# A change to a kernel

A Trainium2 kernel in raw Bass. Each change is traced through the code before it is run; then its result is given, and at the end why.

## The inputs

From the reference program:

~~~python
D_MODEL = 2048
BATCH = 1
SEQ = 256
DEPTH = 1
ATT_HEAD_DIM = 128
ATT_HEADS_PER_GROUP = 8
DILATION_GROUPS = ((128, 1), (512, 4), (2048, 16))
N_ATT_GROUPS = len(DILATION_GROUPS)
ATT_GROUP_WIDTH = ATT_HEADS_PER_GROUP * ATT_HEAD_DIM
ROPE_DIM = ATT_HEAD_DIM // 4
ROPE_THETA = 500000.0
ATT_BLOCK = 128
RET_HEADS = 8
RET_QK_DIM = D_MODEL // 16
RET_V_DIM = 2 * RET_QK_DIM
RET_CHUNK = 128
RET_ROT_BASE = 10000.0
N_EXPERT_GROUPS = 4
EXPERTS_PER_GROUP = 8
N_EXPERTS = N_EXPERT_GROUPS * EXPERTS_PER_GROUP
TOP_K = 2
EXPERT_HIDDEN = D_MODEL // 4
MOE_BLOCK = 128
ALPHA = (2.0 * DEPTH) ** 0.25
BETA = (8.0 * DEPTH) ** -0.25
LN_EPS = 1e-5
NEG_INF = -1e30
IN_SPLITS = (N_ATT_GROUPS * ATT_GROUP_WIDTH,) * 3 + (RET_HEADS * RET_QK_DIM,) * 2 + (RET_HEADS * RET_V_DIM,) * 2 + (D_MODEL,) * 2
IN_WIDTH = sum(IN_SPLITS)
kernel_name = "hybrid_dilated_attn_retention_hmoe_deepnorm"
_drawn_inputs = setup_inputs
def setup_inputs(seed: int = 0) -> dict:
    key = jax.random.key(seed)
    ks = jax.random.split(key, 17)
    f32 = jnp.float32
    L, D = DEPTH, D_MODEL
    nrm = lambda k, shape, scale: jax.random.normal(k, shape, f32) * scale
    return {
        "x": nrm(ks[0], (BATCH, SEQ, D), 1.0),
        "positions": jnp.broadcast_to(jnp.arange(SEQ, dtype=jnp.int32), (BATCH, SEQ)),
        "w_in": nrm(ks[1], (L, D, IN_WIDTH), D ** -0.5),
        "w_branch_attn": nrm(ks[2], (L, ATT_GROUP_WIDTH, D), ATT_GROUP_WIDTH ** -0.5),
        "w_branch_ret": nrm(ks[3], (L, RET_HEADS * RET_V_DIM, D), (RET_HEADS * RET_V_DIM) ** -0.5),
        "w_out": nrm(ks[4], (L, D, D), BETA * D ** -0.5),
        "ln1_scale": 1.0 + nrm(ks[5], (L, D), 0.02),
        "ln1_bias": nrm(ks[6], (L, D), 0.02),
        "w_group_router": nrm(ks[7], (L, D, N_EXPERT_GROUPS), D ** -0.5),
        "b_group_router": nrm(ks[8], (L, N_EXPERT_GROUPS), 0.01),
        "w_expert_router": nrm(ks[9], (L, N_EXPERT_GROUPS, D, EXPERTS_PER_GROUP), D ** -0.5),
        "b_expert_router": nrm(ks[10], (L, N_EXPERT_GROUPS, EXPERTS_PER_GROUP), 0.01),
        "w_expert_gate": nrm(ks[11], (L, N_EXPERTS, D, EXPERT_HIDDEN), D ** -0.5),
        "w_expert_up": nrm(ks[12], (L, N_EXPERTS, D, EXPERT_HIDDEN), D ** -0.5),
        "w_expert_down": nrm(ks[13], (L, N_EXPERTS, EXPERT_HIDDEN, D), BETA * EXPERT_HIDDEN ** -0.5),
        "ln2_scale": 1.0 + nrm(ks[14], (L, D), 0.02),
        "ln2_bias": nrm(ks[15], (L, D), 0.02),
    }
def setup_inputs(seed=0):
    import zlib
    import numpy as np
    out = dict(_drawn_inputs(seed))
    spreads = {}
    factors = {'b_group_router': 18.636, 'b_expert_router': 8.0, 'ln2_scale': 7.768, 'ln2_bias': 7.664}
    for name, (base, spread) in spreads.items():
        noise = np.random.default_rng([zlib.crc32(name.encode()), seed]).standard_normal(out[name].shape)
        drawn = base * np.exp(spread * noise) if base else spread * noise
        out[name] = __import__('jax').numpy.asarray(drawn.astype(out[name].dtype))
    for name, factor in factors.items():
        out[name] = (out[name] * factor).astype(out[name].dtype)
    return out
~~~

## The kernel

This version passes the check below. Parts that the changes do not touch are left out, as marked.

~~~python
import math
from contextlib import ExitStack
import numpy as np
import concourse.bass as bass
from concourse import mybir
F32 = mybir.dt.float32
F32R = mybir.dt.float32r
I32 = mybir.dt.int32
ALU = mybir.AluOpType
ACT = mybir.ActivationFunctionType
AX_X = mybir.AxisListType.X
P = 128
SEQ = 256
TOK = SEQ // P
D = 2048
KD = D // P
CH = 512
DH = 128
GROUPS = ((128, 1), (512, 4), (2048, 16))
NG = len(GROUPS)
HEADS = 8
HH = HEADS // 2
# ... lines 23 to 25 left out
AW = HEADS * DH
RW = HEADS * RV
NE, NGRP, EPG = 32, 4, 8
HID = 512
KH = HID // P
ROWS = 64
ASSIGN = SEQ * 2
MORE = ASSIGN // ROWS
ALPHA = 2.0 ** 0.25
# ... lines 35 to 43 left out
CHUNKS = (
    [("qa", g, Q_A + AW * g, CH) for g in range(NG)]
    + [("ka", g, K_A + AW * g, CH) for g in range(NG)]
    + [("va", g, V_A + AW * g, CH) for g in range(NG)]
    + [("qr", 0, Q_R, CH), ("kr", 0, K_R, CH)]
    + [("vr", i, V_R + CH * i, 2 * CH) for i in range(2)]
# ... lines 50 to 52 left out
NC = len(CHUNKS)
KT = 2
TPC = KD // KT
TILES = NC * TPC
RING = 4
ROTS = [c for c in range(NC) if CHUNKS[c][0] in ("qa", "ka", "qr", "kr")]
GRS = [c for c in range(NC) if CHUNKS[c][0] == "gr"]
NATS = sorted(ROTS + GRS)
# ... lines 61 to 68 stand in the diff
NT = len(TURNS)
BR_TILES = (AW + RW) // P // KT
BR = 4 * BR_TILES
OUT = 4 * TPC
# ... lines 73 to 82 stand in the diff
NI = ROT_A + ROT_R
# ... lines 84 to 87 left out
C_MASK = C_KS + 2 * TOK * HH
# ... lines 89 to 100 left out
    col = C_MASK
# ... lines 102 to 115 left out
    for half in range(2):
# ... lines 117 to 131 left out
def build(nc, x, positions, w_in, w_branch_attn, w_branch_ret, w_out, ln1_scale, ln1_bias,
# ... lines 133 to 136 left out
    def at(name, kb, shape, dtype=F32):
        return nc.alloc_sbuf_tensor_at(name, [P, *shape], dtype, offset=base + int(kb * KB) // 32 * 32)
# ... lines 139 to 141 left out
    XH = at("XH", 0, [KD, SEQ], F32R)
    XL = at("XL", 16, [KD, SEQ], F32R)
# ... lines 144 to 154 left out
    OT = at("OT", 156, [HEADS, SEQ])
    RT = at("RT", 164, [2 * HEADS, SEQ])
    NAT = at("NAT", 180, [TOK, CH])
# ... lines 158 to 163 left out
    ON = at("ON", 203.2, [TOK, DH])
# ... lines 165 to 171 left out
    RS = at("RS", 206.85, [TOK])
    EPS = at("EPS", 207.75, [TOK])
    BST = at("BST", 206.9, [TOK, 6])
    MV = at("MV", 206.95, [TOK, 2])
# ... lines 176 to 185 left out
    RH = at("RH", 0, [2 * HEADS, SEQ], F32R)
    RL = at("RL", 16, [2 * HEADS, SEQ], F32R)
    OH = at("OH", 132, [HEADS, SEQ], F32R)
    OL = at("OL", 140, [HEADS, SEQ], F32R)
    MT = at("MT", 164, [KD, SEQ])
    MH = at("MH", 0, [KD, SEQ], F32R)
# ... lines 192 to 198 stand in the diff
    XT = at("XT", 0, [KD, ASSIGN + ROWS])
    RC = at("RC", 196, [R_END])
    WR = at("WR", 199.75, [KD, NGRP + NE])
    LSB = at("LSB", 202.05, [2, KD])
    BR_B = at("BR_B", 202.2, [NGRP + NE])
    SEL = at("SEL", 72, [TOK, ASSIGN], F32R)
# ... lines 205 to 233 left out
    LATER = at("LATER", 78, [2, TOK, NE])
    AC = small("AC", [TOK, NE])
    CUM = small("CUM", [TOK, NE])
# ... lines 237 to 248 left out
    ITAB = small("ITAB", [2 * MORE + 1 + NE], I32)
    XE = at("XE", 36, [KD, ROWS])
    TG = at("TG", 40, [HID])
    SG = at("SG", 42, [HID])
    HB = at("HB", 44, [HID])
# ... lines 254 to 260 left out
    DIAG = at("DIAG", 68, [2, 2 * TOK, P])
# ... lines 262 to 272 left out
    PS = ctx.enter_context(nc.psum_tensor("PS", [P, 8, CH], F32))
# ... lines 274 to 276 left out
    def sem(name):
        return ctx.enter_context(nc.semaphore(name))
    raw_landed = [sem(f"raw_landed{i}") for i in range(RING)]
    hi_done, lo_done, tile_used = sem("hi_done"), sem("lo_done"), sem("tile_used")
    sums_read = sem("sums_read")
    x_landed = [sem(f"x_landed{q}") for q in range(4)]
    pos_landed, c_landed, m_landed = sem("pos_landed"), sem("c_landed"), sem("m_landed")
    x_turned, x_high, x_low, red_done, trig_done = (sem("x_turned"), sem("x_high"), sem("x_low"),
                                                    sem("red_done"), sem("trig_done"))
    nat_ready, rotated, g_used = sem("nat_ready"), sem("rotated"), sem("g_used")
    turned, turn_read = sem("turned"), sem("turn_read")
# ... lines 288 to 290 left out
    r_scored, r_masked, r_done, r_stats, r_rstd, r_norm, r_turned, r_read = (
        sem("r_scored"), sem("r_masked"), sem("r_done"), sem("r_stats"), sem("r_rstd"),
        sem("r_norm"), sem("r_turned"), sem("r_read"))
    b_high, b_low, m_ready, m_turned, m_read = (sem("b_high"), sem("b_low"), sem("m_ready"),
                                                sem("m_turned"), sem("m_read"))
    y_read, xc_landed, z_done = sem("y_read"), sem("xc_landed"), sem("z_done")
    m_high, m_low = sem("m_high"), sem("m_low")
    rc_landed, wr_landed, ln_stats, ln_rstd, nmr_ready, zn_dve, zn_act = (
        sem("rc_landed"), sem("wr_landed"), sem("ln_stats"), sem("ln_rstd"), sem("nmr_ready"),
        sem("zn_dve"), sem("zn_act"))
# ... lines 301 to 303 left out
    placed, counts_read, diag_ready, row_sums, row_read = (sem("placed"), sem("counts_read"),
                                                           sem("diag_ready"), sem("row_sums"),
                                                           sem("row_read"))
    g_max, g_exp, v_diff, v_exp, assigned, counted, val_ready, row_done, table_ready = (
# ... lines 308 to 314 stand in the diff
    y_act, y_dve, g_ready, spread, added = (sem("y_act"), sem("y_dve"), sem("g_ready"),
                                            sem("spread"), sem("added"))
    s1_landed, s2_landed, scaled, c_stats, c_rstd, rows_done, stored = (
        sem("s1_landed"), sem("s2_landed"), sem("scaled"), sem("c_stats"), sem("c_rstd"),
        sem("rows_done"), sem("stored"))
    x_rows = x.rearrange("b (t p) d -> p (b t) d", p=P)
    out_rows = out.rearrange("b (t p) d -> p (b t) d", p=P)
    w_in_k = w_in.rearrange("l (k p) n -> p (l k) n", p=P)
# ... lines 323 to 331 stand in the diff
        eng.wait_ge(lo_done, tile + 1)
        eng.dma_start(RAW[:, i % RING], src).then_inc(raw_landed[i % RING], 16)
# ... lines 334 to 337 left out
    def split_low(dve, tile, i):
        dve.wait_ge(hi_done, tile + 1)
        dve.tensor_tensor(WL[:, i % RING], RAW[:, i % RING], WH[:, i % RING].bitcast(F32),
                          ALU.subtract).then_inc(lo_done, 1)
    def multiply_tile(pe, tile, i, high, low, k0, bank, first, last):
        pe.wait_ge(lo_done, tile + RING + 1)
        for j in range(KT):
            for t in range(TOK):
                hs, ls = (s[:, k0 + j, t * P:(t + 1) * P] for s in (high, low))
                wh, wl = WH[:, i % RING, j], WL[:, i % RING, j]
                end = last and j == KT - 1
                pe.matmul(PS[:, bank + t], hs, wh, start=first and j == 0, stop=False)
                pe.matmul(PS[:, bank + t], hs, wl, start=False, stop=False)
                mm = pe.matmul(PS[:, bank + t], ls, wh, start=False, stop=end)
        mm.then_inc(tile_used, 1)
        return mm
    block = ctx.enter_context(nc.Block())
    @block.sync
    def _(sp):
        def load_x(q):
# ... lines 358 to 371 stand in the diff
                                         allow_slow_non_contiguous=True).then_inc(pos_landed, 16)
# ... lines 373 to 426 stand in the diff
        with sp.Fori(1, NE) as e:
            load_expert(e, e)
        sp.wait_ge(xt_sums, KD)
# ... lines 430 to 433 left out
        with sp.If(n_more > 0):
            with sp.Fori(0, MORE) as i:
                with sp.If(i < n_more):
                    expert = sp.value_load(ITAB[0:1, bass.ds(i, 1)], min_val=0, max_val=NE - 1)
                    load_expert(i + NE, expert)
        for n in range(2 * TOK):
            sp.wait_ge(rows_done, n + 1)
            t, c0 = n // 2, (n % 2) * 2 * CH
            sp.dma_start(out_rows[:, t, c0:c0 + 2 * CH], Z[:, t, c0:c0 + 2 * CH]).then_inc(stored, 16)
        sp.wait_ge(stored, 16 * 2 * TOK)
# ... lines 444 to 450 stand in the diff
                pe.wait_ge(x_landed[b // 2], 16)
            if b >= X_BANKS:
                pe.wait_ge(x_low, b - X_BANKS + 1)
            for k in (2 * b, 2 * b + 1):
                for t in range(TOK):
                    c0 = (k % 2) * SEQ + t * P
                    mm = pe.transpose(PS[:, 2 + b % X_BANKS, c0:c0 + P], XN[:, t, k * P:(k + 1) * P], ident)
            mm.then_inc(x_turned, 1)
        turn_x(0)
        turn_x(1)
        def chunk_read(half, c):
            if c in NATS:
                pe.wait_ge(nat_ready, half * len(NATS) + NATS.index(c) + 1)
            else:
                pe.wait_ge(sums_read, half * NP + PLAIN.index(c) + 2)
# ... lines 466 to 536 left out
        for half in range(2):
# ... lines 538 to 552 stand in the diff
                    if p == ATT_AT[h] + 5:
# ... lines 554 to 561 left out
                        ret_turn(half, h)
# ... lines 563 to 569 stand in the diff
                pe.wait_ge(m_read, TOK * (j - 1) + t + 1)
            for b in range(4):
# ... lines 572 to 589 stand in the diff
                        turn_merged(j, t)
        for n in range(OUT):
# ... lines 592 to 598 left out
            if j == 0:
# ... lines 600 to 611 stand in the diff
                mm = pe.matmul(PS[64 * j:64 * j + NR, 0, 0:SEQ], WR[:, 2 * b + j], X1T[:, 2 * b + j],
# ... lines 613 to 624 stand in the diff
        logits_of(6)
# ... lines 626 to 641 left out
        def sort_rows(k):
# ... lines 643 to 647 left out
            for t in range(TOK):
                if k == 0:
# ... lines 650 to 683 stand in the diff
                for n in range(2):
                    pe.wait_ge(added, item * 4 + (2 * t + n + 1))
# ... lines 686 to 693 left out
        for c in range(9):
# ... lines 695 to 703 stand in the diff
                    pe.wait_ge(row_read, 1)
                pe.matmul(PS[:, 1], ones, DIAG[:, c - 5].rearrange("p a n -> p (a n)"), start=True,
                          stop=True).then_inc(row_sums, 1)
            if c == 7:
# ... lines 708 to 711 left out
                pe.matmul(PS[0:1, 1, 2 * MORE:2 * MORE + 1], VAL[:, 2:3], rid[:, 0:1], start=True,
                          stop=True).then_inc(row_done, 1)
# ... lines 714 to 721 stand in the diff
            expert(e)
# ... lines 723 to 729 left out
    def _(act):
        act.sem_inc(tile_used, RING)
        act.sem_inc(sums_read, 1)
        act.sem_inc(turn_read, 1)
        def high_x(b):
# ... lines 735 to 746 stand in the diff
                    act.wait_ge(turned, half * NT + turn_index("chunk", before[-1], 1) + 1)
                elif before:
                    act.wait_ge(g_used, half * len(GRS) + GRS.index(before[-1]) + 1)
                if kind == "gr":
                    act.activation(TH[:], src, ACT.Tanh, scale=0.5)
                act.activation(NAT[:], src, ACT.Copy).then_inc(nat_ready, 1)
            elif kind == "va":
                act.activation(VA[:, g], src, ACT.Copy).then_inc(sums_read, 1)
            elif kind == "vr":
                act.activation(VR[:, g], src, ACT.Copy).then_inc(sums_read, 1)
            else:
                dst = GT[:, half:half + 1, g // 2, :, (g % 2) * CH:(g % 2 + 1) * CH]
                act.activation(dst.rearrange("p o t n -> p (o t) n"), src, ACT.Tanh,
                               scale=0.5).then_inc(sums_read, 1)
# ... lines 761 to 777 left out
        def att_pt(half, h):
            act.wait_ge(p_turned, half * HH + h + 1)
            act.activation(PT[:, NG * P:KEYS], PS[:, S1:S2 + 1].rearrange("p b n -> p (b n)")[:, 0:NG * SEQ],
                           ACT.Copy).then_inc(pt_act, 1)
        def ret_read(half, h):
# ... lines 783 to 793 stand in the diff
                for n, (q, kind, a, t) in enumerate(TURNS):
                    if p == q + LAG:
# ... lines 796 to 799 left out
                for h in range(HH):
                    if p == ATT_AT[h] + LAG:
                        att_exp(half, h)
                    if p == ATT_AT[h] + 5 + LAG:
# ... lines 804 to 847 stand in the diff
                mm = act.activation(X1T[:, k], PS[:, b, (k % 2) * SEQ:(k % 2 + 1) * SEQ], ACT.Identity,
                                    bias=LSB[:, 1, k:k + 1], scale=LSB[:, 0, k:k + 1])
# ... lines 850 to 861 left out
        for k in range(KD):
            act.wait_ge(xt_sums, k + 1)
            if k == 6:
                act.wait_ge(scaled, 1)
# ... lines 866 to 877 stand in the diff
                               scale=WROW[:, 0:1]).then_inc(y_act, 1)
# ... lines 879 to 881 left out
        with act.If(n_more > 0):
            with act.Fori(0, MORE) as i:
                with act.If(i < n_more):
                    expert(i + NE)
    @block.vector
# ... lines 887 to 892 stand in the diff
                dve.drain()
# ... lines 894 to 924 left out
        def low_x(b):
            dve.wait_ge(x_high, b + 1)
# ... lines 927 to 935 stand in the diff
            cos, sin, n = (COS_A, SIN_A, ROT_A) if kind in ("qa", "ka") else (COS_R, SIN_R, ROT_R)
            nat = NAT[:].rearrange("p t (h d) -> p t h d", h=HH)
            tmp = TH[:].rearrange("p t (h d) -> p t h d", h=HH)
            def rows(tab, a, b):
# ... lines 940 to 943 left out
            dve.tensor_tensor(nat[:, :, :, 0:2 * n], nat[:, :, :, 0:2 * n], rows(cos, 0, 2 * n), ALU.mult)
# ... lines 945 to 956 stand in the diff
# ... lines 957 to 984 left out
        def ret_norm(half, h):
# ... lines 986 to 993 left out
            for t in range(TOK):
                dve.tensor_scalar(RN[:, t], PS[:, S1, t * RV:(t + 1) * RV], MV[:, t, 0:1], RSTD[:, t:t + 1],
                                  ALU.subtract, ALU.mult)
            dve.drain()
# ... lines 998 to 1008 stand in the diff
                    tables()
# ... lines 1010 to 1015 stand in the diff
                    if p == ATT_AT[h] + 5 + LAG:
# ... lines 1017 to 1019 left out
                    if p == RET_AT[h] + LAG:
# ... lines 1021 to 1069 stand in the diff
        residual(3)
        dve.drain()
        dve.memset(NHF[:], -0.5)
        for t in range(TOK):
            last = dve.bn_aggr(MV1[:, t], BS1[:, t].rearrange("p j s -> p (j s)"))
# ... lines 1075 to 1077 left out
        for j in range(4):
            cols = slice(j * CH, (j + 1) * CH)
# ... lines 1080 to 1086 stand in the diff
                last = dve.tensor_scalar(X1T[:, k], PS[:, b, (k % 2) * SEQ:(k % 2 + 1) * SEQ],
                                         LSB[:, 0, k:k + 1], LSB[:, 1, k:k + 1], ALU.mult, ALU.add)
            last.then_inc(x1_dve, 1)
# ... lines 1090 to 1238 left out
        for f, rows in enumerate((YPR, WTR)):
# ... lines 1240 to 1246 left out
        def expert(item, first=False):
# ... lines 1248 to 1270 left out
        def add_rows(item, tiles=range(TOK)):
# ... lines 1272 to 1277 left out
        expert(0, first=True)
# ... lines 1279 to 1306 left out
    def _(pool):
# ... lines 1308 to 1314 left out
        for half in range(2):
# ... lines 1316 to 1322 left out
        pool.wait_ge(xt_stored, KD)
# ... lines 1324 to 1337 stand in the diff
    ctx.close()
# ... lines 1339 to 1357 left out
~~~

## The check

Each version is built for the chip and then run in the instruction-level simulator with its race detector on. The run must end, and the outputs must be finite and agree with the reference within bounds. A version can fail by a data race, a semaphore race, a deadlock, NaN or inf, wrong values, a read of memory that it has not written, or a refusal by the build. The simulator fills memory that was never written with NaN and refuses most reads of bytes that still belong to an earlier tile.

## Change 1, to the kernel above

~~~diff
--- before.py
+++ after.py
@@ -61,8 +61,10 @@
 PLAIN = [c for c in range(NC) if c not in NATS]
 NP = len(PLAIN)
 LAG = 2
+def pair(half, c):
+    return 2 * ((half * NC + c) % 2)
 READ = {c: TPC * c + TPC - 1 + LAG for c in range(NC)}
-ATT_AT = [65, 84, 97, 110]
+ATT_AT = [65, 86, 98, 110]
 RET_AT = [121 + 6 * h for h in range(HH)]
 TURNS = sorted([(READ[c] + 3 + 3 * t, "chunk", c, t) for c in ROTS for t in range(TOK)]
                + [(ATT_AT[h] + 13, "head", h, 0) for h in range(HH)])
@@ -73,10 +75,29 @@
 T2 = 2 * TILES
 T3 = T2 + BR
 T4 = T3 + OUT
+NA = AW // P // KT
+def branch_tile(n):
+    j, i = divmod(n, BR_TILES)
+    if j < 3:
+        return (j, True, i) if i < NA else (j, False, i - NA)
+    return (j, False, i) if i < BR_TILES - NA else (j, True, i - BR_TILES + NA)
+A_END = [BR_TILES * j + NA - 1 for j in range(3)] + [BR - 1]
+R_END_AT = [BR_TILES * (j + 1) - 1 for j in range(3)] + [BR - 1 - NA]
+M_PAIRS = {-1: 0, 0: 1, 1: 2, 2: 3, 3: 4, 4: 5, 7: 6, 8: 7}
+M_READ = {6: 0, 7: 1}
+def out_pair(j):
+    return 2 * ((j + 1) % 2)
+KQ = 8
+UNITS = 6
+GU = 4
+KB2 = KH // (UNITS - GU)
+QS = KD // KQ
+WR_LOADS = QS * (1 + NGRP) + 4
 X_BANKS = 6
-ANGLES_AT, TRIG_AT, TABLES_AT = (2, 3, 4), 5, 6
-EARLY_AT = (20, 25, 30)
-EARLY_SLOTS = (4, 5, 9)
+X_AFTER = ((0,), (1,), (2, 3), (4, 5), (6, 7))
+ANGLES_AT, TRIG_AT, TABLES_AT = (4, 5, 6), 7, 8
+EARLY = {14: 1, 26: 2}
+LATE = {10: 0, 13: 3, 16: 4, 19: 5}
 KEYS = NG * P + NG * SEQ
 C_ID = 0
 C_INV = C_ID + P
@@ -192,7 +213,7 @@
     ML = at("ML", 16, [KD, SEQ], F32R)
     Z = at("Z", 180, [TOK, D])
     XC = at("XC", 176, [TOK, CH])
-    W = at("W", 80, [12, 4 * CH])
+    W = at("W", 80, [UNITS, 8 * CH])
     X1T = at("X1T", 0, [KD, SEQ])
     ZH = at("ZH", 36, [TOK, D], F32R)
     ZL = at("ZL", 52, [TOK, D], F32R)
@@ -308,7 +329,7 @@
         sem("g_max"), sem("g_exp"), sem("v_diff"), sem("v_exp"), sem("assigned"), sem("counted"),
         sem("val_ready"), sem("row_done"), sem("table_ready"))
     sel_ready, xt_sums, xt_stored, pad_done = sem("sel_ready"), sem("xt_sums"), sem("xt_stored"), sem("pad_done")
-    w_landed = [sem(f"w_landed{c}") for c in range(12)]
+    w_landed = [sem(f"w_landed{c}") for c in range(UNITS)]
     w_used, xe_ready, tanh_done, h_ready, h_turned, ht_ready = (
         sem("w_used"), sem("xe_ready"), sem("tanh_done"), sem("h_ready"),
         sem("h_turned"), sem("ht_ready"))
@@ -323,9 +344,11 @@
     w_a_k = w_branch_attn.rearrange("l (k p) n -> p (l k) n", p=P)
     w_r_k = w_branch_ret.rearrange("l (k p) n -> p (l k) n", p=P)
     w_o_k = w_out.rearrange("l (k p) n -> p (l k) n", p=P)
-    gate_w = w_expert_gate.rearrange("l e (k p) h -> p (l e) k h", p=P)
-    up_w = w_expert_up.rearrange("l e (k p) h -> p (l e) k h", p=P)
-    down_w = w_expert_down.rearrange("l e (k p) d -> p (l e) k d", p=P)
+    gate_w = w_expert_gate.rearrange("l e (j p k) h -> p (l e) j (k h)", p=P, k=KQ)
+    up_w = w_expert_up.rearrange("l e (j p k) h -> p (l e) j (k h)", p=P, k=KQ)
+    down_w = w_expert_down.rearrange("l e (p u b) d -> p (l e) u (b d)", u=UNITS - GU, b=KB2)
+    def channels(row, k):
+        return row.rearrange("p (j c k) -> p j k c", j=QS, k=KQ)[:, k // KQ, k % KQ]
     def turn_index(kind, a, t=0):
         return next(n for n, (_, kd, b, u) in enumerate(TURNS) if (kd, b, u) == (kind, a, t))
     def load_tile(eng, tile, i, src):
@@ -358,14 +381,13 @@
             sp.dma_start(XN[:, :, q * CH:(q + 1) * CH], x_rows[:, :, q * CH:(q + 1) * CH]).then_inc(x_landed[q], 16)
         sp.sem_inc(lo_done, RING)
         sp.dma_start(CST[:, 0:C_FIRST], consts[:, 0:C_FIRST]).then_inc(c_landed, 16)
-        load_x(0)
         for half in range(2):
             for c, (_, _, col, step) in enumerate(CHUNKS):
                 for i in range(TPC):
                     load_tile(sp, half * TILES + c * TPC + i, i,
                               w_in_k[:, KT * i:KT * i + KT, half * step + col:half * step + col + CH])
                     if half == 0 and c == 0:
-                        if i in (1, 2, 3):
+                        if i < 4:
                             load_x(i)
                         if i == 3:
                             sp.dma_start(POSI[:], positions.rearrange("b (t p) -> p (b t)", p=P),
@@ -373,54 +395,56 @@
                         if i == 5:
                             sp.dma_start(CST[:, C_FIRST:C_END], consts[:, C_FIRST:C_END]).then_inc(m_landed, 16)
         def load_slot(item, expert, c):
-            sp.wait_ge(w_used, item * 12 + c + 1)
-            if c < 8:
-                slot = W[:, c].rearrange("p (m k h) -> p m k h", m=2, k=KT)
-                for m, src in enumerate((gate_w, up_w)):
-                    sp.dma_start(slot[:, m], src[:, bass.ds(expert, 1), KT * c:KT * c + KT, :]
-                                 .rearrange("p e k h -> p (e k) h")).then_inc(w_landed[c], 16)
+            sp.wait_ge(w_used, item * UNITS + c + 1)
+            if c < GU:
+                src = (gate_w, up_w)[c % 2]
+                sp.dma_start(W[:, c], src[:, bass.ds(expert, 1), c // 2, :]
+                             .rearrange("p e n -> p (e n)")).then_inc(w_landed[c], 16)
             else:
-                sp.dma_start(W[:, c], down_w[:, bass.ds(expert, 1), c - 8, :]
+                sp.dma_start(W[:, c], down_w[:, bass.ds(expert, 1), c - GU, :]
                              .rearrange("p e d -> p (e d)")).then_inc(w_landed[c], 16)
         def load_expert(item, expert):
-            for c in range(12):
+            for c in range(UNITS):
                 load_slot(item, expert, c)
         for n in range(BR):
-            j, i = divmod(n, BR_TILES)
-            src, k = (w_a_k, i) if i < AW // P // KT else (w_r_k, i - AW // P // KT)
-            load_tile(sp, T2 + n, n, src[:, KT * k:KT * k + KT, j * CH:(j + 1) * CH])
-            if n == 20:
-                sp.wait_ge(b_low, 3 * HEADS)
-            if n in EARLY_AT:
-                load_slot(0, 0, EARLY_SLOTS[EARLY_AT.index(n)])
-        late = [c for c in range(12) if c not in EARLY_SLOTS]
+            j, a, i = branch_tile(n)
+            load_tile(sp, T2 + n, n, (w_a_k if a else w_r_k)[:, KT * i:KT * i + KT, j * CH:(j + 1) * CH])
+            if n in EARLY:
+                sp.wait_ge(tile_used, T2 + RING)
+                load_slot(0, 0, EARLY[n])
         for n in range(OUT):
             j, i = divmod(n, TPC)
             load_tile(sp, T3 + n, n, w_o_k[:, KT * i:KT * i + KT, j * CH:(j + 1) * CH])
-            if i == TPC - 2:
-                if j == 0:
-                    sp.wait_ge(m_low, KD)
-                else:
-                    sp.wait_ge(z_done, j)
+            if n == 12:
+                sp.wait_ge(m_low, KD)
+                sp.dma_start(XC[:], x_rows[:, :, 0:CH]).then_inc(xc_landed, 16)
+            if i == TPC - 2 and j:
+                sp.wait_ge(z_done, j)
                 sp.dma_start(XC[:], x_rows[:, :, j * CH:(j + 1) * CH]).then_inc(xc_landed, 16)
-            if n == 9:
+            if n == 11:
                 sp.wait_ge(y_read, 8)
                 sp.wait_ge(m_turned, 8)
                 sp.dma_start(RC[:], route_consts).then_inc(rc_landed, 16)
-                sp.dma_start(WR[:, :, 0:NGRP], w_group_router.rearrange("l (k p) g -> p (l k) g", p=P),
-                             allow_slow_non_contiguous=True).then_inc(wr_landed, 16)
-                for g in range(NGRP):
-                    sp.dma_start(WR[:, :, NGRP + EPG * g:NGRP + EPG * g + EPG],
-                                 w_expert_router[:, g].rearrange("l (k p) e -> p (l k) e", p=P),
+                for j in range(QS):
+                    ks = slice(KQ * j, KQ * j + KQ)
+                    sp.dma_start(WR[:, ks, 0:NGRP],
+                                 w_group_router.rearrange("l (j p k) g -> p (l j) k g", p=P, k=KQ)[:, j],
                                  allow_slow_non_contiguous=True).then_inc(wr_landed, 16)
+                    for g in range(NGRP):
+                        sp.dma_start(WR[:, ks, NGRP + EPG * g:NGRP + EPG * g + EPG],
+                                     w_expert_router[:, g].rearrange("l (j p k) e -> p (l j) k e", p=P, k=KQ)[:, j],
+                                     allow_slow_non_contiguous=True).then_inc(wr_landed, 16)
                 for m, v in enumerate((ln1_scale, ln1_bias)):
-                    sp.dma_start(LSB[:, m], v.rearrange("l (k p) -> p (l k)", p=P),
+                    sp.dma_start(LSB[:, m].rearrange("p (j k) -> p j k", k=KQ),
+                                 v.rearrange("l (j p k) -> p (l j) k", p=P, k=KQ),
                                  allow_slow_non_contiguous=True).then_inc(wr_landed, 16)
                 sp.dma_start(BR_B[:, 0:NGRP], b_group_router.broadcast_to((P, NGRP))).then_inc(wr_landed, 16)
                 sp.dma_start(BR_B[:, NGRP:NGRP + NE], b_expert_router.rearrange("l g e -> l (g e)")
                              .broadcast_to((P, NE))).then_inc(wr_landed, 16)
-            if n >= 10 and n % 2 == 0 and (n - 10) // 2 < len(late):
-                load_slot(0, 0, late[(n - 10) // 2])
+            if n in LATE:
+                if n == 10:
+                    sp.wait_ge(y_read, 8)
+                load_slot(0, 0, LATE[n])
         sp.wait_ge(tile_used, T4 + RING)
         sp.dma_start(S1B[:], ln1_scale.broadcast_to((P, D))).then_inc(s1_landed, 16)
         sp.dma_start(B1B[:], ln1_bias.broadcast_to((P, D))).then_inc(s1_landed, 16)
@@ -444,7 +468,7 @@
     @block.tensor
     def _(pe):
         ident = CST[:, C_ID:C_ID + P]
-        pe.sem_inc(w_used, 12)
+        pe.sem_inc(w_used, UNITS)
         pe.wait_ge(c_landed, 16)
         def turn_x(b):
             if b % 2 == 0:
@@ -538,15 +562,14 @@
             for p in range(TILES):
                 c, i = divmod(p, TPC)
                 if i == 0:
-                    if c == 0:
-                        pe.wait_ge(sums_read, half * NP + 1)
-                    elif c >= 2:
-                        chunk_read(half, c - 2)
+                    if half * NC + c >= 2:
+                        chunk_read(*divmod(half * NC + c - 2, NC))
                 if half == 0 and p < TPC:
                     pe.wait_ge(x_low, p + 1)
-                mm = multiply_tile(pe, half * TILES + p, p, XH, XL, KT * i, 2 * (c % 2), i == 0, i == TPC - 1)
-                if half == 0 and p + 2 < TPC:
-                    turn_x(p + 2)
+                mm = multiply_tile(pe, half * TILES + p, p, XH, XL, KT * i, pair(half, c), i == 0, i == TPC - 1)
+                if half == 0 and p < 3:
+                    turn_x(2 * p + 2)
+                    turn_x(2 * p + 3)
                 for h in range(HH):
                     if p == ATT_AT[h]:
                         att_scores(half, h)
@@ -563,7 +586,6 @@
                 for n, (q, kind, a, t) in enumerate(TURNS):
                     if p == q:
                         turn(half, n, kind, a, t)
-        na = AW // P // KT
         def turn_merged(j, t):
             pe.wait_ge(m_ready, j + 1)
             if j:
@@ -572,18 +594,20 @@
                 mm = pe.transpose(PS[:, S0 + t, b * P:(b + 1) * P], NAT[:, t, b * P:(b + 1) * P], ident)
             mm.then_inc(m_turned, 1)
         for n in range(BR):
-            j, i = divmod(n, BR_TILES)
-            if i in (0, na):
+            j, a, i = branch_tile(n)
+            if i == 0:
                 if j:
-                    pe.wait_ge(y_read, 2 * (j - 1) + (1 if i == 0 else 2))
+                    pe.wait_ge(y_read, 2 * (j - 1) + (1 if a else 2))
+                elif a:
+                    chunk_read(1, NC - 2)
                 else:
-                    pe.wait_ge(sums_read, 2 * NP + 1)
+                    chunk_read(1, NC - 1)
             if j == 0:
                 pe.wait_ge(b_low, KT * n + KT)
-            if i < na:
-                mm = multiply_tile(pe, T2 + n, n, OH, OL, KT * i, 0, i == 0, i == na - 1)
+            if a:
+                mm = multiply_tile(pe, T2 + n, n, OH, OL, KT * i, 0, i == 0, i == NA - 1)
             else:
-                mm = multiply_tile(pe, T2 + n, n, RH, RL, KT * (i - na), 2, i == na, i == BR_TILES - 1)
+                mm = multiply_tile(pe, T2 + n, n, RH, RL, KT * i, 2, i == 0, i == BR_TILES - NA - 1)
             for j in range(3):
                 for t in range(TOK):
                     if n == BR_TILES * (j + 1) - 1 + 3 + 2 * t:
@@ -600,12 +624,12 @@
                 pe.wait_ge(m_low, KT * i + KT)
             if i == 0 and j >= 2:
                 pe.wait_ge(z_done, j - 1)
-            mm = multiply_tile(pe, T3 + n, n, MH, ML, KT * i, 2 * (j % 2), i == 0, i == TPC - 1)
+            mm = multiply_tile(pe, T3 + n, n, MH, ML, KT * i, out_pair(j), i == 0, i == TPC - 1)
         rid = RC[:, R_ID:R_ID + P]
         upper, ones = RC[:, R_U:R_U + P], RC[:, R_ONE:R_ONE + P]
         NR = NGRP + NE
         pe.wait_ge(rc_landed, 16)
-        pe.wait_ge(wr_landed, 16 * 9)
+        pe.wait_ge(wr_landed, 16 * WR_LOADS)
         def logits_of(b):
             pe.wait_ge(x1_dve if b % 2 else x1_act, b // 2 + 1)
             for j in range(2):
@@ -613,12 +637,12 @@
                                start=b == 0, stop=b == 7)
             return mm
         for b in range(8):
-            pe.wait_ge(zn_dve, b // 2 + 1)
-            pe.wait_ge(zn_act, b // 2 + 1)
+            pe.wait_ge(zn_dve, 2 * (b // 4) + 2)
+            pe.wait_ge(zn_act, 2 * (b // 4) + 2)
             for k in (2 * b, 2 * b + 1):
                 for t in range(TOK):
                     c0 = (k % 2) * SEQ + t * P
-                    mm = pe.transpose(PS[:, b, c0:c0 + P], Z[:, t, k * P:(k + 1) * P], rid)
+                    mm = pe.transpose(PS[:, b, c0:c0 + P], channels(Z[:, t], k), rid)
             mm.then_inc(z_turned, 1)
             if b >= 2:
                 logits_of(b - 2)
@@ -650,34 +674,38 @@
                     pe.wait_ge(sel_ready, t + 1)
                     pe.wait_ge(z_low, t + 1)
                 for part in (ZH, ZL):
-                    mm = pe.matmul(PS[:, bank], part[:, t, k * P:(k + 1) * P], SEL[:, t],
+                    mm = pe.matmul(PS[:, bank], channels(part[:, t], k), SEL[:, t],
                                    start=t == 0 and part is ZH, stop=t == 1 and part is ZL)
             mm.then_inc(xt_sums, 1)
-        def gate_up(item, c, rows):
-            pe.wait_ge(w_landed[c], item * 32 + 32)
-            slot = W[:, c].rearrange("p (m k h) -> p m k h", m=2, k=KT)
-            for j in range(KT):
-                k = KT * c + j
+        def gate_up(item, q, rows):
+            for m in range(2):
+                pe.wait_ge(w_landed[2 * q + m], item * 16 + 16)
+            for j in range(KQ):
+                k = KQ * q + j
                 for m in range(2):
-                    mm = pe.matmul(PS[m * ROWS:(m + 1) * ROWS, 0], rows[:, k, 0:ROWS], slot[:, m, j],
-                                   start=k == 0, stop=k == KD - 1)
-            mm.then_inc(w_used, 1)
+                    mm = pe.matmul(PS[m * ROWS:(m + 1) * ROWS, 0], rows[:, k, 0:ROWS],
+                                   W[:, 2 * q + m, j * HID:(j + 1) * HID], start=k == 0, stop=k == KD - 1)
+            mm.then_inc(w_used, 2)
         def after_gate_up(item):
             pe.wait_ge(table_ready, 1)
             pe.wait_ge(h_ready, item + 1)
             for b in range(KH):
-                mm = pe.transpose(PS[:, 1, b * ROWS:(b + 1) * ROWS], HB[0:ROWS, b * P:(b + 1) * P],
+                mm = pe.transpose(PS[:, 1, b * ROWS:(b + 1) * ROWS],
+                                  HB[0:ROWS].rearrange("p (c b) -> p b c", b=KH)[:, b],
                                   RC[0:ROWS, R_ID:R_ID + ROWS])
             mm.then_inc(h_turned, 1)
             pe.wait_ge(ht_ready, item + 1)
             for b in range(KH):
-                pe.wait_ge(w_landed[8 + b], item * 16 + 16)
+                if b % KB2 == 0:
+                    pe.wait_ge(w_landed[GU + b // KB2], item * 16 + 16)
                 for n in range(2):
                     for m in range(2):
-                        col = (2 * m + n) * CH
+                        col = (b % KB2) * D + (2 * m + n) * CH
                         mm = pe.matmul(PS[m * ROWS:(m + 1) * ROWS, 2 + n], HT[:, b],
-                                       W[:, 8 + b, col:col + CH], start=b == 0, stop=b == KH - 1)
-                mm.then_inc(w_used, 1)
+                                       W[:, GU + b // KB2, col:col + CH], start=b == 0,
+                                       stop=b == KH - 1)
+                if b % KB2 == KB2 - 1:
+                    mm.then_inc(w_used, 1)
         def spread_rows(item):
             pe.wait_ge(g_ready, item + 1)
             for t in range(TOK):
@@ -695,9 +723,9 @@
             if c < 8:
                 sort_rows(2 * c)
                 sort_rows(2 * c + 1)
-            if c >= 1:
+            if c in (4, 8):
                 pe.wait_ge(xt_stored, 2 * c)
-                gate_up(0, c - 1, XT)
+                gate_up(0, c // 4 - 1, XT)
             if c in (5, 6):
                 pe.wait_ge(diag_ready, 1)
                 if c == 6:
@@ -714,8 +742,8 @@
         after_gate_up(0)
         def expert(item):
             pe.wait_ge(xe_ready, item + 1)
-            for c in range(8):
-                gate_up(item, c, XE)
+            for q in range(QS):
+                gate_up(item, q, XE)
             spread_rows(item - 1)
             after_gate_up(item)
         with pe.Fori(1, NE) as e:
@@ -735,12 +763,10 @@
             act.wait_ge(x_turned, b + 1)
             act.activation(XH[:, 2 * b:2 * b + 2].rearrange("p k n -> p (k n)"), PS[:, 2 + b % X_BANKS],
                            ACT.Copy).then_inc(x_high, 1)
-        high_x(0)
-        high_x(1)
         def read_chunk(half, c):
             kind, g, _, _ = CHUNKS[c]
             act.wait_ge(tile_used, half * TILES + TPC * (c + 1) + RING)
-            src = PS[:, 2 * (c % 2):2 * (c % 2) + 2]
+            src = PS[:, pair(half, c):pair(half, c) + 2]
             if c in NATS:
                 before = [d for d in NATS if d < c]
                 if before and before[-1] in ROTS:
@@ -783,11 +809,23 @@
             act.wait_ge(r_turned, half * HH + h + 1)
             act.activation(RT[:, half * 2 * HH + 2 * h:half * 2 * HH + 2 * h + 2].rearrange("p f n -> p (f n)"), PS[:, S2],
                            ACT.Copy).then_inc(r_read, 1)
+        def branch_high(q):
+            for k in (2 * q, 2 * q + 1):
+                high, src = (OH[:, k], OT[:, k]) if k < HEADS else (RH[:, k - HEADS], RT[:, k - HEADS])
+                act.activation(high, src, ACT.Copy).then_inc(b_high, 1)
         for half in range(2):
             for p in range(TILES):
                 split_high(act, half * TILES + p, p, half * (TILES // RING))
-                if half == 0 and p + 2 < TPC:
-                    high_x(p + 2)
+                if half == 1 and p == LAG - 1:
+                    read_chunk(0, NC - 1)
+                if half == 1 and p == TILES - NA:
+                    act.wait_ge(r_done, 2 * HH)
+                    act.wait_ge(turn_read, 2 * NT + 1)
+                if half == 1 and p >= TILES - NA:
+                    branch_high(p - TILES + NA)
+                if half == 0 and p < 5:
+                    for b in X_AFTER[p]:
+                        high_x(b)
                 if half == 0 and p == TRIG_AT:
                     act.wait_ge(red_done, 1)
                     act.activation(TRIG[:], RED[:], ACT.Sin).then_inc(trig_done, 1)
@@ -804,44 +842,42 @@
                         att_pt(half, h)
                     if p == RET_AT[h] + 8 + LAG:
                         ret_read(half, h)
-            read_chunk(half, NC - 1)
-        act.wait_ge(tile_used, T2 + RING)
-        act.wait_ge(r_read, 2 * HH)
-        act.wait_ge(turn_read, 2 * NT + 1)
         def read_merged(j, t):
             act.wait_ge(m_turned, TOK * j + t + 1)
             act.activation(MT[:, 4 * j:4 * j + 4, t * P:(t + 1) * P],
                            PS[:, S0 + t].rearrange("p (b n) -> p b n", b=4),
                            ACT.Copy, scale=0.5).then_inc(m_read, 1)
+        def merged_high(q):
+            for k in (2 * q, 2 * q + 1):
+                act.activation(MH[:, k], MT[:, k], ACT.Copy).then_inc(m_high, 1)
         for n in range(BR):
-            if n < BR_TILES:
-                for k in (2 * n, 2 * n + 1):
-                    high, src = (OH[:, k], OT[:, k]) if k < HEADS else (RH[:, k - HEADS], RT[:, k - HEADS])
-                    act.activation(high, src, ACT.Copy).then_inc(b_high, 1)
             split_high(act, T2 + n, n, T2 // RING)
+            if n == LAG - 1:
+                read_chunk(1, NC - 1)
+                act.wait_ge(r_read, 2 * HH)
+            if NA <= n < BR_TILES:
+                branch_high(n)
             for j in range(3):
                 for t in range(TOK):
                     if n == BR_TILES * (j + 1) - 1 + 5 + 2 * t:
                         read_merged(j, t)
-        act.wait_ge(tile_used, T3 + RING)
+        act.wait_ge(tile_used, T3 - NA + RING)
+        act.wait_ge(m_read, 3 * TOK)
+        merged_high(M_PAIRS[-1])
         for n in range(OUT):
-            for t in range(TOK):
-                if n == 4 + t:
-                    read_merged(3, t)
-            if n == 0:
-                act.wait_ge(m_read, 3 * TOK)
-            if n == 6:
-                act.wait_ge(m_read, 4 * TOK)
-            if n < TPC:
-                for k in (2 * n, 2 * n + 1):
-                    act.activation(MH[:, k], MT[:, k], ACT.Copy).then_inc(m_high, 1)
             split_high(act, T3 + n, n, T3 // RING)
+            if n in M_READ:
+                read_merged(3, M_READ[n])
+                if M_READ[n] == TOK - 1:
+                    act.wait_ge(m_read, 4 * TOK)
+            if n in M_PAIRS:
+                merged_high(M_PAIRS[n])
         act.wait_ge(nmr_ready, 1)
         for j in range(4):
             cols = slice(j * CH, (j + 1) * CH)
             act.activation(Z[:, 1, cols], Z[:, 1, cols], ACT.Identity, bias=NMR[:, 1:2],
                            scale=RSTD1[:, 1:2]).then_inc(zn_act, 1)
-        act.wait_ge(wr_landed, 16 * 9)
+        act.wait_ge(wr_landed, 16 * WR_LOADS)
         for b in range(0, 8, 2):
             act.wait_ge(z_turned, b + 1)
             for k in (2 * b, 2 * b + 1):
@@ -866,12 +902,12 @@
             act.activation(XT[:, k, 0:ASSIGN], PS[:, 2 + k % 6], ACT.Identity, bias=LSB[:, 1, k:k + 1],
                            scale=LSB[:, 0, k:k + 1]).then_inc(xt_stored, 1)
         def expert(item):
-            act.wait_ge(w_used, item * 12 + 12 + 8)
+            act.wait_ge(w_used, item * UNITS + UNITS + GU)
             act.activation(TG[0:ROWS], PS[0:ROWS, 0], ACT.Tanh, scale=0.5).then_inc(tanh_done, 1)
             act.wait_ge(h_turned, item + 1)
             act.activation(HT[:].rearrange("p b n -> p (b n)"), PS[:, 1, 0:KH * ROWS],
                            ACT.Copy).then_inc(ht_ready, 1)
-            act.wait_ge(w_used, item * 12 + 12 + 12)
+            act.wait_ge(w_used, item * UNITS + 2 * UNITS)
             act.wait_ge(g_ready, item + 1)
             for n in range(2):
                 act.activation(YH[:, n * CH:(n + 1) * CH], PS[:, 2 + n], ACT.Copy,
@@ -887,6 +923,7 @@
     def _(dve):
         def angles(part):
             if part == 0:
+                dve.wait_ge(c_landed, 16)
                 dve.wait_ge(pos_landed, 16)
                 dve.tensor_copy(POSF[:], POSI[:])
                 dve.memset(HALFN[:], -0.5)
@@ -927,9 +964,6 @@
             dve.tensor_tensor(XL[:, 2 * b:2 * b + 2].rearrange("p k n -> p (k n)"), PS[:, 2 + b % X_BANKS],
                               XH[:, 2 * b:2 * b + 2].rearrange("p k n -> p (k n)").bitcast(F32),
                               ALU.subtract).then_inc(x_low, 1)
-        dve.wait_ge(c_landed, 16)
-        low_x(0)
-        low_x(1)
         def rotate(half, c):
             kind = CHUNKS[c][0]
             dve.wait_ge(nat_ready, half * len(NATS) + NATS.index(c) + 1)
@@ -945,12 +979,17 @@
             dve.drain()
             last = dve.tensor_tensor(nat[:, :, :, 0:2 * n], nat[:, :, :, 0:2 * n], tmp[:, :, :, 0:2 * n],
                                      ALU.add)
+            if kind in ("qa", "ka"):
+                last.then_inc(rotated, 1)
+        def scale_heads(half, c):
+            kind = CHUNKS[c][0]
+            nat = NAT[:].rearrange("p t (h d) -> p t h d", h=HH)
             if kind in ("qr", "kr"):
                 dve.drain()
                 c0 = C_QS if kind == "qr" else C_KS
                 sc = CST[:, half * TOK * HH + c0:half * TOK * HH + c0 + TOK * HH].rearrange("p (t h) -> p t h", t=TOK)
-                last = dve.tensor_tensor(nat, nat, sc[:, :, :, None].broadcast_to((P, TOK, HH, DH)), ALU.mult)
-            last.then_inc(rotated, 1)
+                dve.tensor_tensor(nat, nat, sc[:, :, :, None].broadcast_to((P, TOK, HH, DH)),
+                                  ALU.mult).then_inc(rotated, 1)
         def gate_rows(half, c):
             dve.wait_ge(nat_ready, half * len(NATS) + NATS.index(c) + 1)
             dve.scalar_tensor_tensor(GR[:, CHUNKS[c][1]], TH[:], 1.0, NAT[:], ALU.add,
@@ -998,11 +1037,20 @@
             dve.wait_ge(g_used, half * len(GRS) + h // 2 + 1)
             dve.scalar_tensor_tensor(RN[:], RN[:], 0.5, GR[:, h // 2, :, (h % 2) * RV:(h % 2 + 1) * RV],
                                      ALU.mult, ALU.mult).then_inc(r_norm, 1)
+        def branch_low(q):
+            for k in (2 * q, 2 * q + 1):
+                dve.wait_ge(b_high, k + 1)
+                low, src, high = ((OL[:, k], OT[:, k], OH[:, k]) if k < HEADS else
+                                  (RL[:, k - HEADS], RT[:, k - HEADS], RH[:, k - HEADS]))
+                dve.tensor_tensor(low, src, high.bitcast(F32), ALU.subtract).then_inc(b_low, 1)
         for half in range(2):
             for p in range(TILES):
                 split_low(dve, half * TILES + p, p)
-                if half == 0 and p + 2 < TPC:
-                    low_x(p + 2)
+                if half == 1 and p >= TILES - NA:
+                    branch_low(p - TILES + NA)
+                if half == 0 and p < 5:
+                    for b in X_AFTER[p]:
+                        low_x(b)
                 if half == 0 and p in ANGLES_AT:
                     angles(ANGLES_AT.index(p))
                 if half == 0 and p == TABLES_AT:
@@ -1010,6 +1058,8 @@
                 for c in NATS:
                     if p == READ[c] + 1:
                         rotate(half, c) if c in ROTS else gate_rows(half, c)
+                    if p == READ[c] + 2 and c in ROTS:
+                        scale_heads(half, c)
                 for h in range(HH):
                     if p == ATT_AT[h] + LAG:
                         att_mask(half, h)
@@ -1021,49 +1071,54 @@
                         ret_mask(half, h)
                     if p == RET_AT[h] + 4 + LAG:
                         ret_norm(half, h)
-        na = AW // P // KT
         def gate_a(j):
-            dve.wait_ge(tile_used, T2 + BR_TILES * j + na + RING)
+            dve.wait_ge(tile_used, T2 + A_END[j] + 1 + RING)
             g = GT[:, j // 2, 0, :, (j % 2) * CH:(j % 2 + 1) * CH]
             dve.scalar_tensor_tensor(TH[:], g, 1.0, PS[:, 0:2], ALU.add, ALU.mult).then_inc(y_read, 1)
         def gate_b(j):
-            dve.wait_ge(tile_used, T2 + BR_TILES * (j + 1) + RING)
+            dve.wait_ge(tile_used, T2 + R_END_AT[j] + 1 + RING)
             if j:
                 dve.wait_ge(m_turned, TOK * j)
             g = GT[:, j // 2, 1, :, (j % 2) * CH:(j % 2 + 1) * CH]
             dve.scalar_tensor_tensor(NAT[:], g, 1.0, PS[:, 2:4], ALU.add, ALU.mult).then_inc(y_read, 1)
+        def merge():
             dve.drain()
             dve.tensor_tensor(NAT[:], NAT[:], TH[:], ALU.add).then_inc(m_ready, 1)
-        for n in range(BR + 2):
-            if n < BR_TILES:
-                for k in (2 * n, 2 * n + 1):
-                    dve.wait_ge(b_high, k + 1)
-                    low, src, high = ((OL[:, k], OT[:, k], OH[:, k]) if k < HEADS else
-                                      (RL[:, k - HEADS], RT[:, k - HEADS], RH[:, k - HEADS]))
-                    dve.tensor_tensor(low, src, high.bitcast(F32), ALU.subtract).then_inc(b_low, 1)
-            if n < BR:
-                split_low(dve, T2 + n, n)
+        def gates_behind(n):
             for j in range(4):
-                if n == BR_TILES * j + na - 1 + LAG:
+                if n == A_END[j] + LAG:
                     gate_a(j)
-                if n == BR_TILES * (j + 1) - 1 + LAG:
+                    if j == 3:
+                        merge()
+                if n == R_END_AT[j] + LAG:
                     gate_b(j)
+                    if j < 3:
+                        merge()
+        for n in range(BR):
+            split_low(dve, T2 + n, n)
+            if NA <= n < BR_TILES:
+                branch_low(n)
+            gates_behind(n)
         def residual(j):
             if j == 0:
                 dve.wait_ge(m_turned, 8)
             dve.wait_ge(xc_landed, 16 * (j + 1))
             dve.wait_ge(tile_used, T3 + TPC * (j + 1) + RING)
             dve.scalar_tensor_tensor(Z[:, :, j * CH:(j + 1) * CH], XC[:], ALPHA,
-                                     PS[:, 2 * (j % 2):2 * (j % 2) + 2], ALU.mult, ALU.add).then_inc(z_done, 1)
+                                     PS[:, out_pair(j):out_pair(j) + 2], ALU.mult, ALU.add).then_inc(z_done, 1)
             dve.drain()
             for t in range(TOK):
                 dve.bn_stats(BS1[:, t, j], Z[:, t, j * CH:(j + 1) * CH])
+        def merged_low(q):
+            for k in (2 * q, 2 * q + 1):
+                dve.wait_ge(m_high, k + 1)
+                dve.tensor_tensor(ML[:, k], MT[:, k], MH[:, k].bitcast(F32), ALU.subtract).then_inc(m_low, 1)
+        merged_low(M_PAIRS[-1])
         for n in range(OUT):
-            if n < TPC:
-                for k in (2 * n, 2 * n + 1):
-                    dve.wait_ge(m_high, k + 1)
-                    dve.tensor_tensor(ML[:, k], MT[:, k], MH[:, k].bitcast(F32), ALU.subtract).then_inc(m_low, 1)
             split_low(dve, T3 + n, n)
+            if n in M_PAIRS:
+                merged_low(M_PAIRS[n])
+            gates_behind(BR + n)
             for j in range(3):
                 if n == TPC * (j + 1) - 1 + LAG:
                     residual(j)
@@ -1080,7 +1135,7 @@
             dve.tensor_scalar(Z[:, 0, cols], Z[:, 0, cols], MV1[:, 0, 0:1], RSTD1[:, 0:1], ALU.subtract,
                               ALU.mult).then_inc(zn_dve, 1)
         dve.wait_ge(rc_landed, 16)
-        dve.wait_ge(wr_landed, 16 * 9)
+        dve.wait_ge(wr_landed, 16 * WR_LOADS)
         for b in range(1, 8, 2):
             dve.wait_ge(z_turned, b + 1)
             for k in (2 * b, 2 * b + 1):
@@ -1324,14 +1379,14 @@
         pool.sem_inc(xe_ready, 1)
         with pool.Fori(1, NE) as e:
             row = pool.value_load(ITAB[0:1, bass.ds(e + (2 * MORE + 1), 1)], min_val=0, max_val=ASSIGN)
-            pool.wait_ge(w_used, e * 12 + 8)
+            pool.wait_ge(w_used, e * UNITS + GU)
             take(e, row)
         n_more = pool.value_load(ITAB[0:1, 2 * MORE:2 * MORE + 1], min_val=0, max_val=MORE)
         with pool.If(n_more > 0):
             with pool.Fori(0, MORE) as i:
                 with pool.If(i < n_more):
                     row = pool.value_load(ITAB[0:1, bass.ds(i + MORE, 1)], min_val=0, max_val=ASSIGN)
-                    pool.wait_ge(w_used, i * 12 + NE * 12 + 8)
+                    pool.wait_ge(w_used, i * UNITS + NE * UNITS + GU)
                     take(i + NE, row)
         for t in range(TOK):
             rstd(MV2[:, t:t + 1, 1], VE2[:, t:t + 1], RSTD2[:, t:t + 1], NHF[:, t:t + 1], c_stats, t + 1, c_rstd)
~~~

### Trace

1. Hunks in order.
 - Constants: `pair(half, c)` for PSUM pairs 0/2, `ATT_AT`, `branch_tile`, `A_END`, `R_END_AT`, `M_PAIRS`, `out_pair`, six W units, `X_AFTER`, `EARLY`, `LATE`.
 - `W` becomes `[UNITS, 8 * CH]` at 80; `w_landed` has six semaphores; weight views use a new channel order, with `channels`.
 - SP: x loads at i < 4, `load_slot`, `branch_tile` loads, early and late slots, router loads counted by `WR_LOADS`.
 - PE: chunk waits, `turn_x` pacing, branch order, `out_pair`, logits transposes, `gate_up`, down product.
 - ACT: `high_x` pacing, last chunk read deferred, `branch_high`, `merged_high`, `w_used` counts.
 - DVE: `c_landed` wait moved, `low_x` pacing, `scale_heads`, `branch_low`, `gates_behind`, `merged_low`. Pool: `w_used` counts.

2. Start-up. PE turns x banks 0 and 1, multiplies tile 0 after `x_low` 1, turns 2 and 3, multiplies tile 1, turns 4 and 5, then 6 and 7 after tile 2. ACT does b = 0, 1, (2,3), (4,5), (6,7) at p = 0..4. Does tile 2 starve? It needs `x_low` 3; ACT supplies b=2 at p=2, and turn 2 follows tile 0. ACT's p=4 depends on tile 0's WH slot, which tile 0 frees. Turns 6 and 7 reuse banks 2 and 3 after `x_low` 1 and 2. No cycle.

3. Projection pairs. The steps and turn times fit NC = 19 (odd), TILES = 152. Half 0 chunk 18 has `pair` 0; half 1 chunk 0 has 2*(19%2) = 2 and waits for chunk 17; half 1 chunk 1 uses pair 0 and waits for chunk 18, which ACT reads at half 1, p=1. Half 1 chunk 17 uses pair 0 and chunk 18 pair 2; the branch products on 0 and 2 wait for those through `chunk_read(1, NC - 2)` and `chunk_read(1, NC - 1)`. The alternation closes.

4. Rotation. For qr and kr `rotated` now comes from `scale_heads` at READ+2, and PE's turn stands at READ+3. The drain before the scale orders the same-engine read. Attention starts moved to 86 and 98; head turns are 78, 99, 111, 123, distinct from 84, 87, 92, 95. Inner attention stages are left out.

5. Branch inputs. ACT writes OH at p = 148..151 after `r_done` 8 and `turn_read`. RH overlays XH, but is first written at n=4, after `split_high` of T2+4, following `read_chunk(1, NC - 1)` with its wait for `tile_used` T2+RING. XH is dead then. OL and RL follow `b_high`. PE tile n waits `b_low` 2n+2, met in order.

6. Branch products. NA = 4, BR_TILES = 12. j=3 does 8 retention tiles first, then 4 attention tiles; `R_END_AT[3]` = 43, `A_END[3]` = 47. At j=3 PE waits for `y_read` 6 on pair 2 and 5 on pair 0. The gates run b then a, with `merge()` after the second. Sound.

7. Early weight slots. One unit is 8*512*4 = 16384 bytes, so slot 0 is 80..96 KiB, slot 1 is 96..112, slot 2 is 112..128, up to 176. `EARLY = {14: 1, 26: 2}` loads slot 1 after branch tile 14. Before, early slots 4, 5, 9 were 8 KiB each: 112..120, 120..128, 152..160. So 96..112 is newly written during the branch products. Who owns it then?

8. `GT` is declared in left-out lines, but its size follows from its indices: half 2, gate 2, TOK 2, 1024 columns, or 8192 elements. Only F32, F32R and I32 are among the printed dtypes, giving 32 KiB. Its lifetime runs to `gate_a(3)` and `gate_b(3)`. Where can 32 KiB stand?
 - RH/RL hold 0..32; OH/OL 132..148; OT 156..164; RT 164..180; NAT 180..184.
 - RAW, WH and WL are 16 KiB each and still work through OUT. There MH/ML take 0..32, W takes 80..176, XC 176..180 and Z 180..196. Only 32..80 holds all 48 KiB.
 - From 184 upward fewer than 24 KiB remain before the limit, with other buffers there.
 - That leaves 80..132, and the passing code filled 112..128 at n = 20 and 25 without any wait on the gates.
 So GT fits only at 80..112: `GT[:, 0]` in 80..96 and `GT[:, 1]` in 96..112. The declaration is unseen; a narrower dtype there would undo this step.

9. Is that placement consistent with the old schedule? Its early slots skipped 0..3, exactly 80..112, and took slot 9 with a special `b_low` wait. Slots 0..3 came only at OUT n >= 10, after `sp.wait_ge(y_read, 8)` at n=9. Both facts suit a 32 KiB GT at 80.

10. Do waits order slot 1 after the gate reads? Before `load_slot(0, 0, EARLY[n])` at n=14, SP has `load_tile`'s `lo_done` wait and `sp.wait_ge(tile_used, T2 + RING)`; inside, `w_used` 2 is met by the initial credit of 6. None counts `y_read`. DVE reads `GT[:, j // 2, 0, ...]` with j // 2 = 1 in `gate_a(2)` at n = 27+2 = 29, `gate_b(2)` at 37, and for j=3 at 45 and beyond (OUT n=1). Of slots 0 and 1, the `y_read` 8 wait at OUT n=10 now guards slot 0 only. DVE waits `tile_used` there, never `w_landed[1]`. Nothing orders the DMA's write behind DVE's reads. The Trainium skill's DMA page says only the full completion increment shows that data landed.

11. Remaining places. Old slot 9's OT wait may go, since slots 1 and 2 miss OT. LATE slots 3, 4, 5 follow `m_low` 16 waited at n=12, covering MT. Router loads: 2*(1+4)+2+2 = 14 = `WR_LOADS`. W counts: `gate_up` gives 2+2, down gives 1+1, six per item; Pool waits e*6+4 and ACT item*6+10, consistent with the credit of 6. Gate/up channel j*1024+c*8+k matches `channels`; down row c*4+b matches the HB view `(c b)`. `out_pair(0)` = 2 while gate_a(3) reads pair 0; output j=1 uses pair 0 after the `m_low` chain. These close.

12. Forecast: the first fault expected is the early load of slot 1 into 96..112 KiB while the half-1 gate values await reading, an unordered DMA write against DVE reads. Wrong gate values would be its consequence, but the race detector should report first. The doubt is GT's left-out declaration.

Verdict before the run: it fails with a data race (chance of passing: 30 in 100).

### Result

The version read memory that it had not written, or went out of bounds.

~~~text
RuntimeError: Attempt to read data for sbuf tensor GT_54 (id: 12) accessed memory that's potentially conflicting with
  - W_102 (line 159, 
~~~

## Trying a fix

Steps 7 to 10 found this: the message's GT_54 is the gate tensor being read, and its W_102 (line 159, then cut) owns the overlapping slot. EARLY's 14: 1 must move behind y_read 8; LATE at 11 does so, while slot 2 stays early.

~~~diff
--- before.py
+++ after.py
@@ -97,6 +97,6 @@
 X_AFTER = ((0,), (1,), (2, 3), (4, 5), (6, 7))
 ANGLES_AT, TRIG_AT, TABLES_AT = (4, 5, 6), 7, 8
-EARLY = {14: 1, 26: 2}
-LATE = {10: 0, 13: 3, 16: 4, 19: 5}
+EARLY = {26: 2}
+LATE = {10: 0, 11: 1, 13: 3, 16: 4, 19: 5}
 KEYS = NG * P + NG * SEQ
 C_ID = 0
~~~

Slot 1 now follows the y_read 8 wait taken at OUT n = 10, so all eight gate reads precede it. The six slots are still each loaded once and the w_used credit still covers them. DVE reaches its last gate at OUT n = 1 without needing slot 1, so no cycle arises. Slot 2 keeps 112 to 128 KiB, filled no earlier than before. The remaining risk is a second fault elsewhere in this large change. Chance of passing: 80 in 100.

The patched version passed the check.

The run confirms that slot 1 behind `y_read` 8 clears the refusal, though it was not run on a chip. The patch cures the fault: all eight gates are then counted. It gives up slot 1's overlap with the branch products. That `GT` stands at 80 to 112 KiB was inferred from left-out lines, and the pass fits this without proving it.

## Why change 1 failed

The stated check sets the rule: it "refuses most reads of bytes that still belong to an earlier tile", so a weight slot may be loaded over gate values only after their last reader. Before the change, early slots 4, 5 and 9 missed 80 to 112 KiB, and slots 0 to 3 waited for `sp.wait_ge(y_read, 8)`.

A chip would be harmed (not run): expert weights overwrite gate values still to be used, since no wait of SP holds the load behind the later gates.

The trace in hindsight. Steps 7 to 10 reached the cause. Step 12 went wrong: "the race detector should report first". It was assumed, not checked against the stated check, which also refuses most reads of bytes held by another tile. The load is issued fifteen branch tiles before the first affected gate. The loss does not need a close race.

Step 9 is loose: `sp.wait_ge(b_low, 3 * HEADS)` stood at n = 20, ahead of slot 4 as well as slot 9, so it was not special to slot 9 in the order, though of the early slots only slot 9 (152 to 160) reaches `OT` at 156. The patched version's pass gives no reason to doubt the placement in step 8, but the declaration stays unseen.

To carry over. When weight slots are resized or reordered over a shared region, compute each slot's new byte range and compare the wait before its load with the last reader of whatever lives there. If the overlapped bytes carry another tensor's name, weigh a refused read of that tensor beside a race report.
